# A change to a kernel

A Trainium2 kernel in raw Bass. Each change is traced through the code before it is run; then its result is given, and at the end why.

## The inputs

From the reference program:

~~~python
D_MODEL = 1024
BATCH = 1
SEQ = 1024
DEPTH = 1
CHUNK = 64
HEAD_DIM = 64
RWKV_WIDTH = D_MODEL // 2
RWKV_HEADS = RWKV_WIDTH // HEAD_DIM
ATTN_WIDTH = D_MODEL - RWKV_WIDTH
ATTN_HEADS = ATTN_WIDTH // HEAD_DIM
KV_HEADS = 2
GQA_GROUP = ATTN_HEADS // KV_HEADS
KV_WIDTH = KV_HEADS * HEAD_DIM
WINDOW = 128
WINDOW_CHUNKS = WINDOW // CHUNK
DECAY_LORA = 64
AAA_LORA = 64
GATE_LORA = 128
D_FF = -(-8 * D_MODEL // (3 * 256)) * 256
NORM_EPS = 1e-6
GN_EPS = 64e-5
L2_EPS = 1e-12
NEG_INF = -1e30
RWKV_IN_WIDTH = 3 * RWKV_WIDTH + DECAY_LORA + AAA_LORA + GATE_LORA
IN_WIDTH = RWKV_IN_WIDTH + ATTN_WIDTH + 2 * KV_WIDTH
kernel_name = "hybrid_rwkv7_swa_sink_alibi_block"
_drawn_inputs = setup_inputs
def setup_inputs(seed: int = 0) -> dict:
    key = jax.random.key(seed)
    ks = jax.random.split(key, 24)
    nrm = lambda k, shape, s: jax.random.normal(k, shape, jnp.float32) * s
    L = DEPTH
    return {
        "x": nrm(ks[0], (BATCH, SEQ, D_MODEL), 1.0),
        "norm_mix_g": 1.0 + nrm(ks[1], (L, D_MODEL), 0.02),
        "w_in": nrm(ks[2], (L, D_MODEL, IN_WIDTH), D_MODEL ** -0.5),
        "mu_shift": jax.random.uniform(ks[3], (L, RWKV_IN_WIDTH), jnp.float32),
        "w0": nrm(ks[4], (L, RWKV_WIDTH), 0.5),
        "w_up": nrm(ks[5], (L, DECAY_LORA, RWKV_WIDTH), DECAY_LORA ** -0.5),
        "a0": nrm(ks[6], (L, RWKV_WIDTH), 0.5),
        "a_up": nrm(ks[7], (L, AAA_LORA, RWKV_WIDTH), AAA_LORA ** -0.5),
        "g_up": nrm(ks[8], (L, GATE_LORA, RWKV_WIDTH), GATE_LORA ** -0.5),
        "k_k": 0.85 + nrm(ks[9], (L, RWKV_WIDTH), 0.05),
        "k_a": 1.0 + nrm(ks[10], (L, RWKV_WIDTH), 0.05),
        "r_k": nrm(ks[11], (L, RWKV_HEADS, HEAD_DIM), 0.1),
        "gn_g": 1.0 + nrm(ks[12], (L, RWKV_WIDTH), 0.02),
        "gn_b": nrm(ks[13], (L, RWKV_WIDTH), 0.02),
        "sinks": nrm(ks[14], (L, ATTN_HEADS), 1.0),
        "w_out": nrm(ks[15], (L, D_MODEL, D_MODEL), D_MODEL ** -0.5),
        "norm_ffn_g": 1.0 + nrm(ks[16], (L, D_MODEL), 0.02),
        "w_gate_up": nrm(ks[17], (L, D_MODEL, 2 * D_FF), D_MODEL ** -0.5),
        "w_down": nrm(ks[18], (L, D_FF, D_MODEL), D_FF ** -0.5),
        "norm_final_g": 1.0 + nrm(ks[19], (D_MODEL,), 0.02),
    }
def setup_inputs(seed=0):
    import zlib
    import numpy as np
    out = dict(_drawn_inputs(seed))
    spreads = {}
    factors = {'norm_mix_g': 3.053,
     'k_k': 36.311,
     'gn_g': 21.847,
     'gn_b': 21.98,
     'sinks': 25.272,
     'norm_ffn_g': 4.128,
     'norm_final_g': 8.056}
    for name, (base, spread) in spreads.items():
        noise = np.random.default_rng([zlib.crc32(name.encode()), seed]).standard_normal(out[name].shape)
        drawn = base * np.exp(spread * noise) if base else spread * noise
        out[name] = __import__('jax').numpy.asarray(drawn.astype(out[name].dtype))
    for name, factor in factors.items():
        out[name] = (out[name] * factor).astype(out[name].dtype)
    return out
~~~

## The kernel

This version passes the check below. Parts that the changes do not touch are left out, as marked.

~~~python
from contextlib import ExitStack
import numpy as np
import concourse.bass as bass
from concourse import mybir
ALU = mybir.AluOpType
ACT = mybir.ActivationFunctionType
AX_X = mybir.AxisListType.X
F32 = mybir.dt.float32
F32R = mybir.dt.float32r
U32 = mybir.dt.uint32
P = 128
T = 1024
D = 1024
NT = T // P
KD = D // P
HD = 64
H = 8
NP = H // 2
# ... lines 19 to 22 left out
FF = 2816
HALF = 512
GROUPS = [6, 8, 8]
PLAIN = 2
PAIRS = FF // P - PLAIN
BAND = 192
DECAY = float(np.exp(-0.5))
# ... lines 30 to 35 left out
R_MU, R_A0, R_KK, R_KA, R_RK, R_GG, R_GB, R_N1, R_N2, R_END = np.cumsum(
    [0, NRW, NP, NP, NP, NP, NP, NP, KD, KD]).tolist()
# ... lines 38 to 62 left out
def hybrid_block(nc, x_t, par_in, w_in, w0, w_up, a_up, g_up, sinks, w_out, w_gate_up, w_down, norm_final_g,
                 consts, bias_in, out):
    root = ExitStack()
    def sem(name):
        return root.enter_context(nc.semaphore(name))
    BASE = (nc.sbuf_base + 31) // 32 * 32
    K = 1024
    def at(name, kb, shape, dt=F32):
        return nc.alloc_sbuf_tensor_at(name, shape, dt, offset=BASE + int(kb * K))
# ... lines 72 to 74 left out
    x_dram = nc.dram_tensor("x1_scratch", (P, KD, T), F32, kind="Internal").ap()
    h_dram = nc.dram_tensor("hid_scratch", (FF // P, P, T), F32, kind="Internal").ap()
    d_i = nc.dram_tensor("inv_scratch", (64 * (16 * P + 16),), F32, kind="Internal").ap()
    with root:
# ... lines 79 to 112 left out
            def result(self, eng, job, t):
                b = self.bank_of[job]
                eng.wait_ge(full[b], self.before(job, t) + 1)
                return bank[b]
            def emptied(self, eng, job, t):
                eng.wait_ge(free[self.bank_of[job]], self.before(job, t) + 1)
            def read(self, ins, job):
                ins.then_inc(free[self.bank_of[job]], 1)
        class Order:
            def __init__(self, eng, name):
                self.eng, self.sem, self.n, self.turn, self.per = eng, sem(name), 0, 0, 0
            def __call__(self, ins):
                ins.then_inc(self.sem, 1)
                self.n += 1
                self.eng.wait_ge(self.sem, self.turn + self.n)
            def tile(self, t, per):
                assert self.per in (0, per) and (not self.per or self.n == self.origin + per)
                if not self.per:
                    self.origin, self.per = self.n, per
                self.turn, self.n = t * per, self.origin
            def leave(self, tiles):
                assert self.n == self.origin + self.per
                self.n, self.turn, self.per = self.origin + self.per * tiles, 0, 0
        cst = at("cst", 0, [P, C_END])
        par = at("par", 7.0625, [P, R_END])
# ... lines 138 to 185 left out
        S, Sn = at("S", 142, [P, NP, P]), at("Sn", 144, [P, NP, P])
# ... lines 187 to 192 left out
        LA, LV, LM, LY = (at(n, kb, [64, w]) for n, kb, w in (("LA", 197, 320), ("LV", 198.5, 320), ("LM", 200, 512),
# ... lines 194 to 196 left out
        x1 = at("x1", 72, [P, KD, T])
        RING2 = 104
        x1hi, x1lo = at("x1hi", 128, [P, KD, T], F32R), at("x1lo", 160, [P, KD, T], F32R)
        xsq = at("xsq", 192, [P, 2, T])
# ... lines 201 to 207 stand in the diff
        sum1, sum2, land_c = at("sum1", 100, [P, HALF]), at("sum2", 102, [P, HALF]), at("land_c", 100, [P, 2, HALF])
        raw_a = at("raw_a", 104, [P, 4, HALF])
        strips = at("strips", 128, [P, 4, 2, HALF])
        raw_b = at("raw_b", 160, [P, 4, 2, HALF])[:, :, 1, :]
        p1 = [strips[:, i, 1, :] for i in range(2)]
        p5, sum4 = (strips[:, i, 1, :] for i in (2, 3))
# ... lines 214 to 226 left out
        class Layer:
# ... lines 228 to 235 left out
            def load(self, sp, s, turn, tile, rows=0, first=False):
                if not first:
                    sp.wait_ge(self.ring.lo_ready, 2 * turn + (2 * self.t0 + s - 1))
                sp.dma_start(self.ring.raw[:, s, 0:self.kt, :],
                             self.view[bass.ds(tile, 1), :, rows:rows + self.kt, :].rearrange("o p k c -> (o p) k c")
                             ).then_inc(self.ring.landed[s], 16)
            def split_hi(self, act, s, turn, first=False):
                act.wait_ge(self.ring.landed[s], 16 * turn + (16 * self.t0 + 16))
                if isinstance(turn, int) and turn == self.first and self.follows is not None:
                    self.follows.J.result(act, f"{s}1", turn - 1)
                elif isinstance(turn, int) and turn == 0 and self.prev is not None:
                    self.prev.J.result(act, f"{s}1", self.prev.n - 1)
                elif not first:
                    act.wait_ge(full[self.J.bank_of[f"{s}1"]], self.J.before(f"{s}1", turn))
                act.activation(self.ring.hi[:, s, 0:self.kt, :], self.ring.raw[:, s, 0:self.kt, :], ACT.Copy
                               ).then_inc(self.ring.hi_ready, 1)
            def split_lo(self, dve, s, turn):
                dve.wait_ge(self.ring.hi_ready, 2 * turn + (2 * self.t0 + s + 1))
                dve.tensor_tensor(self.ring.lo[:, s, 0:self.kt, :], self.ring.raw[:, s, 0:self.kt, :],
                                  self.ring.hi[:, s, 0:self.kt, :].bitcast(F32), ALU.subtract
                                  ).then_inc(self.ring.lo_ready, 1)
# ... lines 257 to 273 left out
            def some(self, pe, s, half, turn, ahi, alo, ks, low, high, ready):
                if low == 0:
                    pe.wait_ge(self.ring.lo_ready, 2 * turn + (2 * self.t0 + s + 1))
                    self.J.claim(pe, f"{s}{half}", turn)
                c = slice(half * HALF, half * HALF + HALF)
                for n in range(low, high):
                    if s == half == 0:
                        ready(n)
                    for i, (wpart, apart) in enumerate(((self.ring.hi, ahi), (self.ring.hi, alo), (self.ring.lo, ahi))):
                        mm = pe.matmul(bank[self.J.bank_of[f"{s}{half}"]][:, :], wpart[:, s, ks[n], :], apart[:, ks[n], c],
                                       start=n == 0 and i == 0, stop=n == len(ks) - 1 and i == 2)
                if high == len(ks):
                    self.J.done(mm, f"{s}{half}")
# ... lines 287 to 297 left out
        ring1, ring2 = Ring("ring1", RING1), Ring("ring2", RING2)
# ... lines 299 to 350 left out
        def stage1_tensor(pe):
            def ready(k):
# ... lines 353 to 391 left out
        def stage1_vector(dve):
            dve.memset(small[:, 32:33], EPS).then_inc(s_c0, 1)
            dve.wait_ge(s_par, 16)
            def low(k):
                dve.wait_ge(s_hh, k + 1)
                dve.scalar_tensor_tensor(hlo[:, k, :], xin[:, k, :], par[:, R_N1 + k:R_N1 + k + 1],
                                         hhi[:, k, :].bitcast(F32), ALU.mult, ALU.subtract).then_inc(s_hl, 1)
# ... lines 399 to 428 left out
            for n in range(2):
# ... lines 430 to 436 stand in the diff
        s_zd = sem("s_zd")
        s_rnx, s_tm, s_gm = sem("s4_rnx"), sem("s4_tm"), sem("s4_gm")
        s_sqr, s_nrm, s_root, s_rn, s_prod = (sem(f"s4_{n}") for n in ("sq", "nrm", "root", "rn", "prod"))
# ... lines 440 to 606 left out
        def stage2_tensor(pe):
# ... lines 608 to 616 left out
            def sums(p):
                if p == 0:
                    VT.claim(pe, "ss", 0)
                pe.wait_ge(s_sqr, p + 1)
                for t in range(NT):
                    mm = pe.matmul(bank[7][:, 8 * t + 2 * p:8 * t + 2 * p + 2], sq[:, t * P:(t + 1) * P],
                                   cst[:, C_PAIR:C_PAIR + 2], start=t == 0 and p == 0, stop=t == NT - 1 and p == NP - 1,
                                   skip_group_check=True)
                mm.then_inc(s_ssp, 1) if p < NP - 1 else VT.done(mm, "ss")
# ... lines 626 to 637 left out
            def last_turns(turn, s, half):
# ... lines 639 to 644 left out
                elif 6 <= n <= 9:
                    if n == 6:
                        pe.wait_ge(s_wd, 1)
                        pe.wait_ge(s_wup, 32)
                        pe.wait_ge(s_z2, 4)
                    decay(2 * n - 12, 2 * n - 11)
            for turn in range(nsh, NIN // 2):
# ... lines 652 to 658 stand in the diff
                 [(f"sc{p}", p) for p in range(NP)] + [("rn", 0), ("g", 7), ("bs", 1)])
# ... lines 660 to 834 left out
        def stage3_vector(dve):
# ... lines 836 to 841 left out
            def body(t, live, more):
# ... lines 843 to 851 left out
                if more:
                    sc = sb[(t + 1) % 2]
                    if t >= 1:
                        A.result(dve, f"pt{NP - 1}", t - 1)
                    for p in range(NP):
                        b = A.result(dve, f"sc{p}", t)
                        ins = dve.scalar_tensor_tensor(sc[:, 2 * p:2 * p + 2, :],
# ... lines 859 to 894 left out
        class Plan:
# ... lines 896 to 907 left out
            def result(self, eng, job, t):
                b, n = self.at[job, t]
                eng.wait_ge(full[b], n + 1)
                return bank[b]
            def bank(self, job, t):
                return bank[self.at[job, t][0]]
            def emptied(self, eng, job, t):
                b, n = self.at[job, t]
                eng.wait_ge(free[b], n + 1)
            def read(self, ins, job, t):
                ins.then_inc(free[self.at[job, t][0]], 1)
        def plan_cum(t):
            return [("cum0", t, 1), ("cum1", t, 7)] if t < NT else []
        def plan_next(t):
            return ([("bt", t, 0), ("kt", t, 3)] if t < NT - 1 else []) + (
                [("k2", t, 1), ("k3", t, 7)] if t < NT else [])
# ... lines 924 to 933 stand in the diff
            order5 += [("R", t, 0), ("O", t, 5), ("U", t, 2)]
            order5 += ([("S", t, 3)] if t < NT - 1 else []) + plan_k(t + 1) + plan_next(t + 1) + plan_b(t + 2)
        C = Plan(order5 + [("ot", NT - 1, 7)])
        OUT = Layer(ring2, w_out, KD, KD // 2)
        s_m, s_mlo, s_xr = sem("s_mhi"), sem("s_mlo"), sem("s_xr")
# ... lines 939 to 960 left out
        def exponentials(act, t, *js):
            for j in js:
# ... lines 963 to 970 left out
                ins = act.activation(einv[:, c, :], v[:, :, 1:P + 1], ACT.Exp, scale=DECAY)
# ... lines 972 to 1244 left out
        def stage5_vector(dve):
# ... lines 1246 to 1269 left out
            def lanes(t):
# ... lines 1271 to 1295 left out
                for w, count in ((4, 2), (8, 1)):
# ... lines 1297 to 1306 left out
                    for o, cu, sq_ in at_:
                        ins = dve.tensor_reduce(block(LV, o + w, w), cube(cu, w), AX_X, ALU.add)
# ... lines 1309 to 1332 left out
            for t in range(NT):
                last = t == NT - 1
# ... lines 1335 to 1354 left out
                if not last:
# ... lines 1356 to 1358 left out
                    for e in range(2):
                        r = slice(HD * e, HD * e + HD)
                        ins = dve.tensor_tensor(Sn[r, :, r], b[r, :].rearrange("p (a n) -> p a n", a=NP)[:, :, r],
# ... lines 1362 to 1369 left out
                ins = dve.tensor_tensor(oc[:, :, :], o, mean.unsqueeze(2).to_broadcast([P, H, HD]), ALU.subtract)
# ... lines 1371 to 1382 left out
        s_x1, s_xsq, s_x1hi, s_x1lo, s_acc, s_dg2 = (sem(f"s6_{n}") for n in ("x1", "xsq", "x1hi", "x1lo", "acc", "diag"))
        N2 = Jobs([("col", 4), ("rs0", 4), ("rs1", 5)])
        N2.end(1)
        def layer_of(b):
# ... lines 1387 to 1392 stand in the diff
            C.result(sp, "y21", NT - 1)
# ... lines 1394 to 1396 left out
            sp.dma_start(x1[:, 4:8, :], x_t[:, 4:8, :]).then_inc(s_xr, 16)
            for s in range(2):
                OUT.load(sp, s, 1, 2 + s)
            for k in range(KD):
                s = k % 2
                if k + 4 < KD:
                    OUT.load(sp, s, (k + 4) // 2, k + 4)
# ... lines 1404 to 1410 stand in the diff
                    OUT.products(pe, s, turn, mhi, mlo)
# ... lines 1412 to 1429 left out
        def stage6_scalar(act):
# ... lines 1431 to 1436 stand in the diff
                act.wait_ge(s_mlo, KD)
                act.activation(x1hi[:, k, :], x1[:, k, :], ACT.Copy, scale=par[:, R_N2 + k:R_N2 + k + 1]).then_inc(s_x1hi, 1)
# ... lines 1439 to 1448 stand in the diff
                b = N2.result(act, f"rs{half}", 0)
                N2.read(act.activation(rsb2[:, half * HALF:(half + 1) * HALF], b[:, :], ACT.Copy), f"rs{half}")
        def stage6_vector(dve):
# ... lines 1452 to 1459 left out
            for k in range(KD):
# ... lines 1461 to 1464 left out
                for half in range(2):
# ... lines 1466 to 1469 left out
                    dve.sem_inc(s_x1, 1)
                if k >= 2:
                    add_squares(k - 1)
                dve.wait_ge(s_x1hi, k + 1)
# ... lines 1474 to 1493 stand in the diff
        gu_order, slot, place, parts = [], {}, {}, {}
        for i, j in enumerate(("p1", "p6", "p5", "p2", "p7", "p3", "p4")):
# ... lines 1496 to 1506 left out
        for n in range(PAIRS):
# ... lines 1508 to 1518 stand in the diff
            if (j, n) in parts:
                eng.wait_ge(s_part, parts[j, n] + 1)
# ... lines 1521 to 1528 left out
        def landing(f):
            g = group_of(f)
# ... lines 1531 to 1537 stand in the diff
            return sum(landing(g)[0] == i for g in range(f))
        def stage7_sync(sp):
            for s in range(2):
                GUC.load(sp, s, 1, 1 + s * FF // P)
            def load(n):
                for s in range(2):
                    f = n + PLAIN
                    sp.dma_start(raw_tiles(n)[:, 2 * s:2 * s + 2, :],
                                 w_gate_up[f + s * FF // P, :, :, :].rearrange("p (a k) c -> p a (k c)", a=2)
                                 ).then_inc(s_raw[n % 2], 16)
# ... lines 1548 to 1559 stand in the diff
            spill(0)
            GUC.J.result(sp, "11", 1)
            load(1)
            spill(1)
            for n in range(PAIRS):
                sp.wait_ge(s_alo, place["p4", n] + 1)
                if n + 2 < PAIRS:
# ... lines 1567 to 1578 stand in the diff
            for k in range(KD - 1):
                sp.dma_start(x1[:, k, :], x_dram[:, k, :]).then_inc(s_xr2[k // 4], 16)
            spill(PAIRS - 1 + PLAIN)
            sp.wait_ge(s_hl7, GROUPS[0])
# ... lines 1583 to 1612 stand in the diff
                    pool.wait_ge(s_alo, place["p3", n - 1] + 1)
                else:
                    pool.wait_ge(s_tlo, 4)
                pool.tensor_tensor(sum1[:, :], r[:, 2, :], r[:, 3, :], ALU.add).then_inc(s_sums, 1)
                pool.wait_ge(s_sums, 4 * n + 1)
                pool.tensor_tensor(sum2[:, :], sum1[:, :], r[:, 0, :], ALU.subtract).then_inc(s_sums, 1)
                pool.tensor_tensor(r[:, 2, :], r[:, 0, :], r[:, 2, :], ALU.subtract).then_inc(s_sums, 1)
                if n == 0:
# ... lines 1621 to 1649 stand in the diff
                if j in ("p1", "p2", "p4"):
                    act.wait_ge(s_raw[n % 2], 32 * (n // 2) + 32)
                else:
                    act.wait_ge(s_sums, 4 * n + {"p5": 1, "p6": 2, "p7": 3, "p3": 4}[j])
                if n == 0:
                    act.wait_ge(s_tlo, 4)
                act.activation(ahi[:, slot[j], :], weight_part(j, n), ACT.Copy).then_inc(s_ahi, 1)
            def hidden_high(f):
                g = group_of(f)
                i, src = landing(f)
                if g == 0:
# ... lines 1661 to 1680 stand in the diff
                high(j, 0)
            def keep_p1(n):
# ... lines 1683 to 1685 left out
                act.activation(p1[n % 2], V.bank("X", n)[:, :], ACT.Copy).then_inc(s_p1, 1)
# ... lines 1687 to 1689 left out
            for n in range(PAIRS):
                more = n + 1 < PAIRS
# ... lines 1692 to 1710 stand in the diff
                    high("p3", n + 1)
# ... lines 1712 to 1715 left out
                if more:
                    if n + 2 < PAIRS:
                        high("p1", n + 2)
                    high("p4", n + 1)
                else:
# ... lines 1721 to 1737 stand in the diff
            def gate(f):
                for half, c in enumerate((lows, highs)):
                    b = GUC.J.result(dve, f"0{half}", f)
                    if f:
                        dve.wait_ge(s_sil, 2 * f - 1 + half)
                    GUC.J.read(dve.tensor_tensor(gat[half][:, :], b[:, :], rsb2[:, c], ALU.mult), f"0{half}")
# ... lines 1744 to 1760 stand in the diff
                                  ).then_inc(s_alo, 1)
            def hidden_low(f):
                g = group_of(f)
                dve.wait_ge(s_hh7, f + 1)
                hi, lo = (m[:, f - first_of[g], :].rearrange("p (a n) -> p a n", a=2) for m in HID[g])
# ... lines 1766 to 1785 stand in the diff
                dve.wait_ge(s_sil, 2 * f)
                dve.tensor_tensor(gat[1][:, :], y, p1[n % 2], ALU.add).then_inc(s_u2, 1)
                low("p4", n)
# ... lines 1789 to 1795 stand in the diff
                V.emptied(dve, "X", n)
                dve.sem_inc(s_gat, 1)
                if more:
                    low("p5", n + 1)
# ... lines 1800 to 1828 stand in the diff
                    hidden_low(4)
                    hidden_low(5)
# ... lines 1831 to 1856 stand in the diff
            for s in range(2):
                GUC.products(pe, s, 1, x1hi, x1lo)
# ... lines 1859 to 1892 left out
            for gi, layer in enumerate(DN):
# ... lines 1894 to 1909 stand in the diff
                first_half_tensor(pe, 4 * s)
                DN[-1].products(pe, s, DN[-1].n - 1, *HID[-1])
        s_gf, s_sq8, s_sum, s_rms, s_inv, s_fa, s_fb, s_out = (
            sem(f"s8_{n}") for n in ("gain", "sq", "sum", "rms", "inv", "fin_a", "fin_b", "out"))
        FA = Jobs([(f"{n}", 4 + n) for n in range(4)])
# ... lines 1915 to 1929 stand in the diff
        def first_half_vector(dve, t0):
# ... lines 1931 to 1935 left out
        def stage8_sync(sp):
            DN[-2].J.result(sp, "11", DN[-2].n - 1)
            sp.dma_start(gfin[:, :], norm_final_g.unsqueeze(0).to_broadcast([P, D])).then_inc(s_gf, 16)
            for t in range(NT):
                sp.wait_ge(s_fa, t + 1)
                sp.wait_ge(s_fb, t + 1)
# ... lines 1942 to 1950 stand in the diff
        def stage8_scalar(act):
# ... lines 1952 to 1954 left out
            def root(n):
                c = slice(4 * n, 4 * n + 4)
                act.wait_ge(s_sum, n + 1)
                act.activation(st[:, 2, c], st[:, 2, c], ACT.Sqrt, bias=small[:, 32:33], scale=1.0 / D).then_inc(s_rms, 1)
# ... lines 1959 to 2009 left out
def by_tiles(w):
    rows, cols = w.shape
    return np.ascontiguousarray(w.reshape(rows // P, P, cols // P, P).transpose(2, 1, 0, 3))
def packed(inputs):
    a = {name: np.asarray(v) for name, v in inputs.items()}
    rows = [a[n][0].reshape(-1, P) for n in ("mu_shift", "a0", "k_k", "k_a", "r_k", "gn_g", "gn_b", "norm_mix_g",
# ... lines 2016 to 2022 left out
def kernel(**inputs):
# ... lines 2024 to 2028 left out
    given.update(consts=constants(), alibi=alibi())
    for name, a in given.items():
        arrays[f"in_{name}"] = a
        args.append(nc.dram_tensor(f"in_{name}", a.shape, mybir.dt.from_np(a.dtype), kind="ExternalInput").ap())
    args.append(nc.dram_tensor("out_0", (1, T, D), F32, kind="ExternalOutput").ap())
# ... lines 2034 to 2036 left out
~~~

## The check

Each version is built for the chip and then run in the instruction-level simulator with its race detector on. The run must end, and the outputs must be finite and agree with the reference within bounds. A version can fail by a data race, a semaphore race, a deadlock, NaN or inf, wrong values, a read of memory that it has not written, or a refusal by the build. The simulator fills memory that was never written with NaN and refuses most reads of bytes that still belong to an earlier tile.

## Change 1, to the kernel above

~~~diff
--- before.py
+++ after.py
@@ -201,7 +201,8 @@
         dg2 = at("dg2", 192, [P, NT, P])
         rsb2 = at("rsb2", 200, [P, T])
         rms2 = small[:, 48:56]
-        sil, hid, land = at("sil", 192, [P, T]), at("hid", 196, [P, T]), at("land", 192, [P, 3, T])
+        sil, land = at("sil", 192, [P, T]), at("land", 192, [P, 2, T])
+        hid = [at("hid0", 124, [P, T]), at("hid1", 196, [P, T])]
         gat = [at("gat0", 5.0625, [P, HALF]), at("gat1", 204, [P, HALF])]
         thi, tlo = at("thi", 8, [P, 4, 4, HALF], F32R), at("tlo", 40, [P, 4, 4, HALF], F32R)
         ahi, alo = at("ahi", 72, [P, 7, HALF], F32R), at("alo", 86, [P, 7, HALF], F32R)
@@ -430,7 +431,7 @@
                 b = JR.result(dve, f"rs{n}", 0)
                 JR.read(dve.tensor_copy(rsb[:, n * HALF:(n + 1) * HALF], b[:, :]), f"rs{n}")
             JR.emptied(dve, "rs1", 0)
-        s_shift, s_praw, s_att, s_z2, s_ks = sem("s_shift"), sem("s_praw"), sem("s_att"), sem("s_z2"), sem("s_ks")
+        s_shift, s_att, s_z2, s_ks = sem("s_shift"), sem("s_att"), sem("s_z2"), sem("s_ks")
         s_wd, s_gd, s_ssp = sem("s_wd"), sem("s_gd"), sem("s_ssp")
         s_aup, s_wup, s_gup, s_sgo, s_vd = sem("s_aup"), sem("s_wup"), sem("s_gup"), sem("s_sgo"), sem("s_vd")
         s_sgd = [sem("s_sgd0"), sem("s_sgd1")]
@@ -652,7 +653,7 @@
                 for s in range(2):
                     IN.products(pe, s, turn, hhi, hlo, after=lambda half: last_turns(turn, s, half))
         s_bias, s_snk, s_zp = sem("s_bias"), sem("s_snk"), sem("s_zp")
-        s_q, s_st, s_sc, s_mx, s_pe, s_pn, s_pv = (sem(f"s3_{n}") for n in ("q", "v", "sc", "mx", "exp", "norm", "pv"))
+        s_q, s_st, s_mx, s_pe, s_pn, s_pv = (sem(f"s3_{n}") for n in ("q", "v", "mx", "exp", "norm", "pv"))
         B = Jobs([(f"a{n}", (4 + n) % 8) for n in range(8)])
         B.end(1)
         A = Jobs([(f"pt{p}", 4 + p % 2) for p in range(NP)] + [("pv", 6)],
@@ -924,10 +925,10 @@
         def plan_k(t):
             return [("k0", t, 4), ("k1", t, 6)] if t < NT else []
         def plan_b(t):
-            return [("b0", t, 4), ("b1", t, 6), ("b2", t, 1), ("b3", t, 7)] if t < NT else []
+            return [("b0", t, 4), ("b1", t, 6), ("b2", t, 2), ("b3", t, 5)] if t < NT else []
         order5 = plan_cum(0) + plan_b(0) + plan_cum(1) + plan_k(0) + plan_next(0) + plan_b(1)
         for t in range(NT):
-            order5 += [("xa0", t, 2), ("xa1", t, 5), ("t10", t, 0), ("t11", t, 6), ("y10", t, 4), ("y11", t, 5)]
+            order5 += [("xa0", t, 1), ("xa1", t, 7), ("t10", t, 0), ("t11", t, 6), ("y10", t, 4), ("y11", t, 5)]
             order5 += [("ot", t - 1, 7)] if t else []
             order5 += [("x10", t, 2), ("x11", t, 3)] + plan_cum(t + 2)
             order5 += [("t20", t, 0), ("t21", t, 6), ("y20", t, 4), ("y21", t, 5)]
@@ -1387,6 +1388,20 @@
             return OUT if b < KD else following[0]
         def turn_of(b):
             return b % KD // 2
+        def moved_high(act, i, n, strip):
+            act.wait_ge(s_tb, n)
+            act.activation(thi[:, i, :, :], strip, ACT.Copy).then_inc(s_thi, 1)
+        def moved_low(dve, i, n, strip):
+            dve.wait_ge(s_thi, n)
+            dve.tensor_tensor(tlo[:, i, :, :], strip, thi[:, i, :, :].bitcast(F32), ALU.subtract).then_inc(s_tlo, 1)
+        def block_sums(dve, k0, k1):
+            a, b = x1[:, k0:k1, 0:HALF], x1[:, k0:k1, HALF:T]
+            c, d = x1[:, 4 + k0:4 + k1, 0:HALF], x1[:, 4 + k0:4 + k1, HALF:T]
+            dve.wait_ge(s_xscale, 4 + k1)
+            dve.tensor_tensor(b, d, b, ALU.subtract).then_inc(s_tb, 1)
+            dve.tensor_tensor(d, d, a, ALU.subtract).then_inc(s_tb, 1)
+            dve.wait_ge(s_tb, 6 if k0 else 3)
+            dve.tensor_tensor(c, c, d, ALU.subtract).then_inc(s_tb, 1)
         def stage6_sync(sp):
             C.result(sp, "b3", NT - 1)
             sp.dma_start(x1[:, 0:4, :], x_t[:, 0:4, :]).then_inc(s_xr, 16)
@@ -1404,7 +1419,7 @@
                 elif k + 4 < KD + 2:
                     GUC.load(sp, s, 0, s * FF // P)
                 sp.wait_ge(s_x1, 2 * k + 2)
-                sp.dma_start(x_dram[:, k, :], x1[:, k, :]).then_inc(s_xs[k // 4], 16)
+                sp.dma_start(x_dram[:, k, :], x1[:, k, :]).then_inc(s_xs[k], 16)
         def stage6_tensor(pe):
             for turn in range(1, OUT.n):
                 for s in range(2):
@@ -1431,6 +1446,10 @@
             act.wait_ge(s_mix, NT)
             for n in range(4, KD):
                 mix_high(act, n)
+            def scaled(k):
+                act.wait_ge(s_xs[k], 16)
+                act.wait_ge(s_x1lo, k + 1)
+                act.activation(x1[:, k, :], x1[:, k, :], ACT.Copy, scale=par[:, R_N2 + k:R_N2 + k + 1]).then_inc(s_xscale, 1)
             for k in range(KD):
                 layer_of(k + 2).split_hi(act, k % 2, turn_of(k + 2))
                 act.wait_ge(s_x1, 2 * k + 2)
@@ -1439,10 +1458,12 @@
                 if k >= 2:
                     act.wait_ge(s_acc, k - 1)
                 act.activation(xsq[:, k % 2, :], x1[:, k, :], ACT.Square).then_inc(s_xsq, 1)
-            for k in range(KD):
-                act.wait_ge(s_xs[k // 4], 64)
-                act.wait_ge(s_x1lo, k + 1)
-                act.activation(x1[:, k, :], x1[:, k, :], ACT.Copy, scale=par[:, R_N2 + k:R_N2 + k + 1]).then_inc(s_xscale, 1)
+                if k >= 2:
+                    scaled(k - 2)
+            scaled(KD - 2)
+            OUT.J.result(act, "11", OUT.n - 1)
+            moved_high(act, 1, 1, x1[:, 0:4, 0:HALF])
+            scaled(KD - 1)
             b = N2.result(act, "col", 0)
             N2.read(act.activation(rms2, b[:, 0:NT], ACT.Sqrt, bias=small[:, 32:33], scale=1.0 / D), "col")
             for half in range(2):
@@ -1474,20 +1495,28 @@
                 dve.scalar_tensor_tensor(x1lo[:, k, :], x1[:, k, :], par[:, R_N2 + k:R_N2 + k + 1],
                                          x1hi[:, k, :].bitcast(F32), ALU.mult, ALU.subtract).then_inc(s_x1lo, 1)
             add_squares(KD - 1)
+            dve.wait_ge(s_xscale, 4)
+            dve.tensor_tensor(x1[:, 0:4, 0:HALF], x1[:, 0:4, HALF:T], x1[:, 0:4, 0:HALF], ALU.subtract).then_inc(s_tb, 1)
+            dve.wait_ge(s_tb, 1)
+            block_sums(dve, 0, 3)
+            moved_low(dve, 1, 1, x1[:, 0:4, 0:HALF])
             N2.emptied(dve, "col", 0)
             dve.reciprocal(rms2, rms2).then_inc(s_dg2, 1)
             dve.wait_ge(s_dg2, 1)
             dve.wait_ge(s_acc, KD - 1)
             for t in range(NT):
                 dve.tensor_scalar(dg2[:, t, :], ident, rms2[:, t:t + 1], None, ALU.mult).then_inc(s_dg2, 1)
-        s_gat, s_sil, s_hida, s_hidb, s_spill, s_hh7, s_hl7 = (
-            sem(f"s7_{n}") for n in ("gat", "sil", "hid_a", "hid_b", "spill", "hh", "hl"))
-        s_xs, s_xscale, s_tb, s_thi, s_tlo = [sem("s7_x1spill0"), sem("s7_x1spill1")], sem("s7_x1scaled"), sem("s7_tb"), sem(
-            "s7_thi"), sem("s7_tlo")
+            block_sums(dve, 3, 4)
+        s_gat, s_sil, s_hida, s_hidb, s_hh7, s_hl7 = (
+            sem(f"s7_{n}") for n in ("gat", "sil", "hid_a", "hid_b", "hh", "hl"))
+        s_spill = [sem("s7_spill0"), sem("s7_spill1")]
+        s_xs, s_xscale = [sem(f"s7_x1spill{i}") for i in range(KD)], sem("s7_x1scaled")
+        s_tb, s_thi, s_tlo = (sem(f"s7_{n}") for n in ("tb", "thi", "tlo"))
         s_raw, s_sums, s_ahi, s_alo, s_part = [sem("s7_raw0"), sem("s7_raw1")], sem("s7_sums"), sem("s7_ahi"), sem(
             "s7_alo"), sem("s7_part")
-        s_p1, s_p5, s_u2, s_u3, s_c22 = (sem(f"s7_{n}") for n in ("p1", "p5", "u2", "u3", "c22"))
-        s_land = [sem(f"s7_land{i}") for i in range(6)]
+        s_p1, s_p5, s_u2, s_u3 = (sem(f"s7_{n}") for n in ("p1", "p5", "u2", "u3"))
+        s_c22, s_added = sem("s7_c22"), sem("s7_added")
+        s_land = [sem(f"s7_land{i}") for i in range(5)]
         s_xr2 = [sem("s7_x1back0"), sem("s7_x1back1")]
         GUC = Layer(ring2, w_gate_up, KD, PLAIN, prev=OUT)
         following = {0: GUC}
@@ -1508,11 +1537,18 @@
             gu_order += [(name, n, b + 4 * (n % 2 == 0)) for b, name in enumerate(("X", "Y", "Z"))]
         V = Plan(gu_order)
         CHAIN = {"p1": "X", "p2": "X", "p6": "Y", "p7": "Y", "p4": "Y", "p5": "Z", "p3": "Z"}
-        DN, f0 = [], 0
-        for gi, G in enumerate(GROUPS):
-            DN.append(Layer(ring2, w_down, G, KD // 2, banks=(0, 1, 2, 3) if gi else (4, 5, 6, 7), prev=DN[-1] if gi else GUC))
+        DN0 = Layer(ring2, w_down, GROUPS[0], 1, banks=(4, 5, 6, 7), prev=GUC)
+        DN = [Layer(ring2, w_down, GROUPS[0], KD // 2 - 1, DN0)]
+        for G in GROUPS[1:]:
+            DN.append(Layer(ring2, w_down, G, KD // 2, prev=DN[-1]))
         first_of = [sum(GROUPS[:gi]) for gi in range(len(GROUPS) + 1)]
         HID = [(mhi, mlo), (x1hi, x1lo), (mhi, mlo)]
+        def hid_of(f):
+            return hid[1] if f < PLAIN else hid[f % 2]
+        def down(gi, turn):
+            return DN0 if gi == turn == 0 else DN[gi]
+        def spilled(eng, f):
+            eng.wait_ge(s_spill[f % 2], 16 * (f // 2) + 16)
         def group_of(f):
             return next(gi for gi in range(len(GROUPS)) if f < first_of[gi + 1])
         def product_done(eng, j, n):
@@ -1531,7 +1567,7 @@
             if g == 0:
                 i = f % 3
                 return i, (land_c[:, :, :] if i == 2 else raw_b[:, 2 * i:2 * i + 2, :])
-            i = (f - first_of[1]) % 3
+            i = (f - first_of[1]) % 2
             return 3 + i, land[:, i, :].rearrange("p (a n) -> p a n", a=2)
         def landed_before(f):
             i = landing(f)[0]
@@ -1548,12 +1584,12 @@
             def spill(f):
                 sp.wait_ge(s_hida, f + 1)
                 sp.wait_ge(s_hidb, f + 1)
-                sp.dma_start(h_dram[f, :, :], hid[:, :]).then_inc(s_spill, 16)
+                sp.dma_start(h_dram[f, :, :], hid_of(f)[:, :]).then_inc(s_spill[f % 2], 16)
             def land_hidden(f):
                 i, dst = landing(f)
-                sp.wait_ge(s_spill, 16 * f + 16)
+                spilled(sp, f)
                 if landed_before(f):
-                    sp.wait_ge(s_hl7, f - 2)
+                    sp.wait_ge(s_hl7, f - (2 if group_of(f) == 0 else 1))
                 sp.dma_start(dst, h_dram[f, :, :].rearrange("p (a n) -> p a n", a=2)).then_inc(s_land[i], 16)
             sp.wait_ge(ring2.lo_ready, 2 * (GUC.t0 + 1) + 2)
             load(0)
@@ -1567,12 +1603,12 @@
                     load(n + 2)
                 elif n + 1 < PAIRS:
                     for s in range(2):
-                        DN[0].load(sp, s, 0, s, rows=0)
-                else:
+                        DN0.load(sp, s, 0, s, rows=0)
+                if n:
+                    spill(n - 1 + PLAIN)
+                if n + 1 == PAIRS:
                     for f in range(3):
                         land_hidden(f)
-                if n:
-                    spill(n - 1 + PLAIN)
             for f in range(3, GROUPS[0]):
                 land_hidden(f)
             V.result(sp, "Y", PAIRS - 1)
@@ -1583,30 +1619,20 @@
             sp.dma_start(x1[:, KD - 1, :], x_dram[:, KD - 1, :]).then_inc(s_xr2[1], 16)
             for gi, layer in enumerate(DN):
                 more = gi + 1 < len(DN)
-                for turn in range(layer.n):
+                for turn in range(KD // 2):
                     for s in range(2):
-                        if turn + 1 < layer.n:
+                        if turn + 1 < KD // 2:
                             layer.load(sp, s, turn + 1, 2 * (turn + 1) + s, rows=first_of[gi])
                         elif more:
                             DN[gi + 1].load(sp, s, 0, s, rows=first_of[gi + 1])
                     if more:
                         f = first_of[gi + 1]
                         if gi == 0 and turn == 0:
-                            sp.wait_ge(s_spill, 16 * FF // P)
-                        for i in range(2 * turn + 3 if turn else 0, min(2 * turn + 5, GROUPS[gi + 1])):
+                            spilled(sp, FF // P - 1)
+                        for i in range(2 * turn + 2 if turn else 0, min(2 * turn + 4, GROUPS[gi + 1])):
                             land_hidden(f + i)
         def stage7_gpsimd(pool):
-            a, b, c, d = x1[:, 0:4, 0:HALF], x1[:, 0:4, HALF:T], x1[:, 4:8, 0:HALF], x1[:, 4:8, HALF:T]
-            pool.wait_ge(s_xscale, 4)
-            pool.tensor_tensor(a, b, a, ALU.subtract).then_inc(s_tb, 1)
-            pool.wait_ge(s_xscale, KD)
-            pool.wait_ge(s_tb, 1)
-            pool.tensor_tensor(b, d, b, ALU.subtract).then_inc(s_tb, 1)
-            pool.wait_ge(s_tb, 2)
-            pool.tensor_tensor(d, d, a, ALU.subtract).then_inc(s_tb, 1)
-            pool.wait_ge(s_tb, 3)
-            pool.tensor_tensor(c, c, d, ALU.subtract).then_inc(s_tb, 1)
-            def sums(n):
+            for n in range(PAIRS):
                 r = raw_tiles(n)
                 pool.wait_ge(s_raw[n % 2], 32 * (n // 2) + 32)
                 if n:
@@ -1621,29 +1647,12 @@
                     GUC.J.result(pool, "11", 1)
                 pool.wait_ge(s_sums, 4 * n + 2)
                 pool.tensor_tensor(sum4, r[:, 1, :], sum2[:, :], ALU.subtract).then_inc(s_sums, 1)
-            high = slice(HALF, T)
-            sums(0)
-            sums(1)
-            for n in range(PAIRS):
-                pool.wait_ge(s_u3, n + 1)
-                pool.wait_ge(s_p5, n + 1)
-                pool.tensor_tensor(hid[:, high], hid[:, high], p5, ALU.add).then_inc(s_c22, 1)
-                pool.wait_ge(s_c22, 2 * n + 1)
-                pool.tensor_tensor(hid[:, high], hid[:, high], rsb2[:, high], ALU.mult).then_inc(s_c22, 1)
-                pool.wait_ge(s_c22, 2 * n + 2)
-                pool.wait_ge(s_sil, 2 * (n + PLAIN) + 2)
-                pool.tensor_tensor(hid[:, high], hid[:, high], sil[:, high], ALU.mult).then_inc(s_hidb, 1)
-                if n + 2 < PAIRS:
-                    sums(n + 2)
         def stage7_scalar(act):
             def silu(f, half):
                 act.wait_ge(s_gat, 2 * f + half + 1)
                 if f:
                     act.wait_ge(s_hidb if half else s_hida, f)
                 act.activation(sil[:, half * HALF:(half + 1) * HALF], gat[half][:, :], ACT.Silu).then_inc(s_sil, 1)
-            def moved_high(i, n, strip):
-                act.wait_ge(s_tb, n)
-                act.activation(thi[:, i, :, :], strip, ACT.Copy).then_inc(s_thi, 1)
             def high(j, n):
                 if n:
                     product_done(act, j, n - 1)
@@ -1661,20 +1670,19 @@
                     product_done(act, ("p6", "p5", "p7")[f // 2], PAIRS - 1)
                 elif f == first_of[1]:
                     act.wait_ge(s_hl7, GROUPS[0])
-                    act.wait_ge(s_spill, 16 * FF // P)
+                    spilled(act, FF // P - 1)
                 elif f == first_of[2]:
                     DN[0].J.result(act, "11", DN[0].n - 1)
                 act.wait_ge(s_land[i], 16 * landed_before(f) + 16)
                 act.activation(HID[g][0][:, f - first_of[g], :].rearrange("p (a n) -> p a n", a=2), src, ACT.Copy
                                ).then_inc(s_hh7, 1)
+            moved_high(act, 0, 6, x1[:, 4:8, HALF:T])
             for half in range(2):
                 silu(0, half)
             GUC.split_hi(act, 0, 1)
-            moved_high(1, 1, x1[:, 0:4, 0:HALF])
-            moved_high(2, 2, x1[:, 0:4, HALF:T])
+            moved_high(act, 2, 5, x1[:, 0:4, HALF:T])
             GUC.split_hi(act, 1, 1)
-            moved_high(0, 3, x1[:, 4:8, HALF:T])
-            moved_high(3, 4, x1[:, 4:8, 0:HALF])
+            moved_high(act, 3, 7, x1[:, 4:8, 0:HALF])
             for half in range(2):
                 silu(1, half)
             for j in ("p1", "p6", "p5", "p2", "p7", "p3"):
@@ -1692,19 +1700,19 @@
                 if more:
                     high("p6", n + 1)
                 else:
-                    DN[0].split_hi(act, 0, 0)
+                    DN0.split_hi(act, 0, 0)
                     hidden_high(0)
                     hidden_high(1)
                 product_done(act, "p5", n)
                 if n:
-                    act.wait_ge(s_c22, 2 * n - 1)
+                    act.wait_ge(s_c22, n)
                 act.activation(p5, V.bank("Z", n)[:, :], ACT.Copy).then_inc(s_p5, 1)
                 if more:
                     high("p5", n + 1)
                     high("p2", n + 1)
                 else:
                     hidden_high(2)
-                    DN[0].split_hi(act, 1, 0)
+                    DN0.split_hi(act, 1, 0)
                 silu(n + PLAIN, 0)
                 if more:
                     high("p7", n + 1)
@@ -1721,17 +1729,16 @@
                     hidden_high(4)
                     hidden_high(5)
             for gi, layer in enumerate(DN):
-                for turn in range(layer.n):
+                for turn in range(KD // 2):
                     if gi + 1 < len(DN):
                         for i in range(2 * turn, 2 * turn + 2):
                             hidden_high(first_of[gi + 1] + i)
                     for s in range(2):
-                        if turn + 1 < layer.n:
+                        if turn + 1 < KD // 2:
                             layer.split_hi(act, s, turn + 1)
                         elif gi + 1 < len(DN):
                             DN[gi + 1].split_hi(act, s, 0)
         def stage7_vector(dve):
-            order = Order(dve, "gu_order")
             N2.emptied(dve, "rs0", 0)
             N2.emptied(dve, "rs1", 0)
             lows, highs = slice(0, HALF), slice(HALF, T)
@@ -1744,17 +1751,14 @@
                     GUC.J.emptied(dve, f"0{half}", f)
                     dve.sem_inc(s_gat, 1)
             def up_(f):
+                if f:
+                    spilled(dve, f - 1)
                 for half, c in enumerate((lows, highs)):
                     b = GUC.J.result(dve, f"1{half}", f)
-                    if f:
-                        dve.wait_ge(s_spill, 16 * f)
-                    GUC.J.read(dve.tensor_tensor(hid[:, c], b[:, :], rsb2[:, c], ALU.mult), f"1{half}")
+                    dve.wait_ge(s_sil, 2 * f + half + 1)
+                    GUC.J.read(dve.tensor_tensor(hid_of(f)[:, c], b[:, :], sil[:, c], ALU.mult), f"1{half}")
                     GUC.J.emptied(dve, f"1{half}", f)
-                    dve.wait_ge(s_sil, 2 * f + half + 1)
-                    dve.tensor_tensor(hid[:, c], hid[:, c], sil[:, c], ALU.mult).then_inc(s_hidb if half else s_hida, 1)
-            def moved_low(i, n, strip):
-                dve.wait_ge(s_thi, n)
-                dve.tensor_tensor(tlo[:, i, :, :], strip, thi[:, i, :, :].bitcast(F32), ALU.subtract).then_inc(s_tlo, 1)
+                    dve.sem_inc(s_hidb if half else s_hida, 1)
             def low(j, n):
                 dve.wait_ge(s_ahi, place[j, n] + 1)
                 dve.tensor_tensor(alo[:, slot[j], :], weight_part(j, n), ahi[:, slot[j], :].bitcast(F32), ALU.subtract
@@ -1766,20 +1770,22 @@
                 dve.tensor_tensor(lo, landing(f)[1], hi.bitcast(F32), ALU.subtract).then_inc(s_hl7, 1)
             gate(0)
             GUC.split_lo(dve, 0, 1)
-            moved_low(1, 1, x1[:, 0:4, 0:HALF])
-            moved_low(2, 2, x1[:, 0:4, HALF:T])
+            moved_low(dve, 0, 2, x1[:, 4:8, HALF:T])
             up_(0)
+            moved_low(dve, 2, 3, x1[:, 0:4, HALF:T])
             GUC.split_lo(dve, 1, 1)
-            moved_low(0, 3, x1[:, 4:8, HALF:T])
-            moved_low(3, 4, x1[:, 4:8, 0:HALF])
+            moved_low(dve, 3, 4, x1[:, 4:8, 0:HALF])
+            dve.wait_ge(s_tlo, 4)
             gate(1)
-            for j in ("p1", "p6", "p5", "p2", "p7"):
+            for j in ("p1", "p6", "p5", "p2"):
                 low(j, 0)
             up_(1)
+            low("p7", 0)
             low("p3", 0)
             low("p1", 1)
             for n in range(PAIRS):
                 f, more = n + PLAIN, n + 1 < PAIRS
+                h = hid_of(f)
                 x, y, z = (V.bank(name, n)[:, :] for name in ("X", "Y", "Z"))
                 product_done(dve, "p6", n)
                 dve.wait_ge(s_p1, n + 1)
@@ -1789,7 +1795,7 @@
                 if more:
                     low("p6", n + 1)
                 else:
-                    DN[0].split_lo(dve, 0, 0)
+                    DN0.split_lo(dve, 0, 0)
                     hidden_low(0)
                 product_done(dve, "p2", n)
                 V.read(dve.tensor_tensor(gat[0][:, :], x, rsb2[:, lows], ALU.mult), "X", n)
@@ -1800,29 +1806,36 @@
                 else:
                     hidden_low(1)
                 product_done(dve, "p7", n)
-                dve.wait_ge(s_spill, 16 * f)
-                dve.tensor_tensor(hid[:, highs], y, p1[n % 2], ALU.add).then_inc(s_u3, 1)
+                if f > PLAIN:
+                    spilled(dve, f - 2)
+                dve.tensor_tensor(h[:, highs], y, p1[n % 2], ALU.add).then_inc(s_u3, 1)
                 if more:
                     low("p2", n + 1)
-                else:
+                dve.wait_ge(s_u3, n + 1)
+                dve.wait_ge(s_p5, n + 1)
+                dve.tensor_tensor(h[:, highs], h[:, highs], p5, ALU.add).then_inc(s_c22, 1)
+                if not more:
                     hidden_low(2)
                 product_done(dve, "p3", n)
                 dve.wait_ge(s_u2, n + 1)
                 V.read(dve.tensor_tensor(gat[1][:, :], z, gat[1][:, :], ALU.add), "Z", n)
+                if more:
+                    low("p7", n + 1)
                 V.emptied(dve, "Z", n)
                 dve.tensor_tensor(gat[1][:, :], gat[1][:, :], rsb2[:, highs], ALU.mult).then_inc(s_gat, 1)
                 if more:
-                    low("p7", n + 1)
                     low("p3", n + 1)
                 else:
-                    DN[0].split_lo(dve, 1, 0)
+                    spilled(dve, f - 1)
+                    DN0.split_lo(dve, 1, 0)
                     hidden_low(3)
                 product_done(dve, "p4", n)
-                V.read(dve.tensor_tensor(hid[:, lows], y, p1[n % 2], ALU.add), "Y", n)
+                V.read(dve.tensor_tensor(h[:, lows], y, p1[n % 2], ALU.add), "Y", n)
+                dve.wait_ge(s_sil, 2 * f + 2)
+                dve.wait_ge(s_c22, n + 1)
+                dve.tensor_tensor(h[:, highs], h[:, highs], sil[:, highs], ALU.mult).then_inc(s_hidb, 1)
                 V.emptied(dve, "Y", n)
-                order(dve.tensor_tensor(hid[:, lows], hid[:, lows], rsb2[:, lows], ALU.mult))
-                dve.wait_ge(s_sil, 2 * f + 1)
-                dve.tensor_tensor(hid[:, lows], hid[:, lows], sil[:, lows], ALU.mult).then_inc(s_hida, 1)
+                dve.tensor_tensor(h[:, lows], h[:, lows], sil[:, lows], ALU.mult).then_inc(s_hida, 1)
                 if n + 2 < PAIRS:
                     low("p1", n + 2)
                 elif not more:
@@ -1831,26 +1844,30 @@
             def add(layer, s, turn):
                 for half in range(2):
                     b = layer.J.result(dve, f"{s}{half}", turn)
-                    v = x1[:, 2 * turn + s, half * HALF:(half + 1) * HALF]
-                    layer.J.read(dve.tensor_tensor(v, b[:, :], v, ALU.add), f"{s}{half}")
-            for gi, layer in enumerate(DN):
+                    c = slice(half * HALF, (half + 1) * HALF)
+                    v, tmp = x1[:, 2 * turn + s, c], gat[half][:, :]
+                    layer.J.read(dve.tensor_tensor(tmp, b[:, :], rsb2[:, c], ALU.mult), f"{s}{half}")
+                    layer.J.emptied(dve, f"{s}{half}", turn)
+                    ins = dve.tensor_tensor(v, tmp, v, ALU.add)
+                    ins.then_inc(s_added, 1)
+            for gi in range(len(DN)):
                 last = gi + 1 == len(DN)
-                for turn in range(layer.n):
+                for turn in range(KD // 2):
+                    layer = down(gi, turn)
                     if not last:
                         for i in range(2 * turn, 2 * turn + 2):
                             hidden_low(first_of[gi + 1] + i)
                     if gi == 0 and turn % 2 == 0:
                         dve.wait_ge(s_xr2[turn // 2], 64)
                     for s in range(2):
-                        if turn + 1 < layer.n:
-                            layer.split_lo(dve, s, turn + 1)
+                        if turn + 1 < KD // 2:
+                            DN[gi].split_lo(dve, s, turn + 1)
                         elif last:
                             first_half_vector(dve, 4 * s)
                         else:
                             DN[gi + 1].split_lo(dve, s, 0)
                         if gi:
-                            for half in range(2):
-                                DN[gi - 1].J.emptied(dve, f"{s}{half}", turn)
+                            dve.wait_ge(s_added, 2 * KD * (gi - 1) + 4 * turn + 2 * s + 2)
                         add(layer, s, turn)
         def stage7_tensor(pe):
             GUC.products_late(pe, 0, x1hi, x1lo, lambda k: pe.wait_ge(s_x1lo, k + 1), norm2_tensor(pe))
@@ -1894,16 +1911,15 @@
                 hi, lo = HID[gi]
                 def ready(k):
                     pe.wait_ge(s_hl7, first_of[gi] + k + 1)
-                last = gi + 1 == len(DN)
                 if gi == 0:
                     for k in range(layer.kt):
                         for s in range(2):
                             for half in range(2):
-                                layer.some(pe, s, half, 0, hi, lo, range(layer.kt), k, k + 1, ready)
+                                DN0.some(pe, s, half, 0, hi, lo, range(layer.kt), k, k + 1, ready)
                 else:
                     for s in range(2):
                         layer.products(pe, s, 0, hi, lo, ready if s == 0 else None)
-                for turn in range(1, layer.n - last):
+                for turn in range(1, KD // 2 - (gi + 1 == len(DN))):
                     for s in range(2):
                         layer.products(pe, s, turn, hi, lo)
             for s in range(2):
@@ -1915,15 +1931,12 @@
         FA.end(2)
         FB = Jobs([(f"{n}", (4 + n) % 8) for n in range(NT)])
         FB.end(1)
-        DNL = DN[-1]
         def by_tokens(pe, b, g, t):
             for k in range(4):
                 mm = pe.transpose(b[:, k * P:(k + 1) * P], x1[:, 4 * g + k, t * P:(t + 1) * P], ident)
             return mm
         def first_half_tensor(pe, t0):
-            for s in range(2):
-                for h in range(2):
-                    DNL.J.emptied(pe, f"{s}{h}", 1)
+            pe.wait_ge(s_added, 2 * KD * (len(GROUPS) - 1) + KD)
             for n in range(4):
                 b = FA.claim(pe, f"{n}", t0 // 4)
                 FA.done(by_tokens(pe, b, 0, t0 + n), f"{n}")
@@ -1942,9 +1955,7 @@
                 sp.dma_start(out[0, t * P:(t + 1) * P, :], fin[:, t, :]).then_inc(s_out, 16)
             sp.wait_ge(s_out, 16 * NT)
         def stage8_tensor(pe):
-            for s in range(2):
-                for h in range(2):
-                    DNL.J.emptied(pe, f"{s}{h}", DNL.n - 1)
+            pe.wait_ge(s_added, 2 * KD * len(GROUPS))
             for t in range(NT):
                 b = FB.claim(pe, f"{t}", 0)
                 FB.done(by_tokens(pe, b, 1, t), f"{t}")
~~~

### Trace

1. Hunks in order.
- SBUF map: `land` shrinks to 192..200 KiB; `hid` becomes two tiles, 124..128 and 196..200.
- `s_praw`, `s_sc` go.
- Stage 5 plan: `b2`/`b3` move to banks 2/5, `xa0`/`xa1` to 1/7.
- Stage 6: x1 spills get one semaphore per `k`, `scaled` moves into the loop, and the x1 strip subtractions move from gpsimd to vector.
- Stage 7: `s_spill` splits by parity, `DN0` is split off, the landing ring has 2 slots, the rsb2 factor moves to the down output, and the highs of hid move to vector.
- Stage 8: waits use `s_added`.

2. Bytes. `rsb2` is 200..204 and must now live until the last `add`. Old `land` ended at 204; the new one ends at 200, so rsb2 survives. `sil` 192..196 and `hid1` 196..200 are disjoint. `hid0` lies in the last 4 KiB before 128. With RING2 at 104 and three 8 KiB parts, that would be slot 1 of the ring's third part, consistent with `lo`; the Ring class is left out.

3. Does hid0 meet a live `lo` slot 1? Its first write is f=2. `up_(1)` on the same queue has already waited for `GUC.J.result(dve, "11", 1)`, so the matmuls reading that slot are finished. Its last contents are f=20, and `spilled(dve, f - 1)` with f=21 precedes `DN0.split_lo(dve, 1, 0)`. Closed.

4. Stage 5 banks. At the end of turn t, bank 2 goes U(t), b2(t+2), x10(t+1); bank 5 goes O(t), b3(t+2), y11(t+1); bank 1 goes k2(t+1), xa0(t+1); bank 7 goes k3(t+1), xa1(t+1). b0 and b1 were already required to be empty before y10 and t11. b3 must now be empty before y11 and needs O(t) read, which xa1(t+1) needed before. Could the reader of b2/b3 stand behind x10, or the O read behind b3? The reader lines are left out. No printed line shows such a cycle.

5. x1 scaling. `scaled(k-2)` waits `s_xs[k-2] >= 16` (one DMA per semaphore) and `s_x1lo >= k-1`. At k=2, the spill of block 0 needs `s_x1 >= 2` and sync's load of block 4, which needs the low split of block 2; its high split is at scalar k=0. At k=7 block 5 is scaled; sync iteration 5 first loads GUC block 9, whose slot was split earlier. Square(k) precedes scaled(k) on the same strict FIFO queue. No circle.

6. Strip arithmetic. `a = b - a` gives tb 1 and is waited for. `block_sums(0,3)` waits `s_xscale >= 7`; `b = d - b` gives 2, `d = d - a` 3, a wait for 3, then `c = c - d` 4. `block_sums(3,4)` waits xscale 8, gives 5 and 6, waits 6, gives 7. The high moves wait 1 (a), 6 (d), 5 (b), 7 (c), each after its strip's last write. Is writing d after `b = d - b` read it a hazard with no wait? It is write-after-read on one engine; the Trainium skill describes VectorE's queue as strict FIFO, and its measured stale cases are reads after writes. The later instruction likely streams its reads and writes after the earlier one's reads. Likely closed.

7. Early thi. `moved_high(act, 1, 1, ...)` writes thi[:,1] at 16..24. If mhi shares those bytes, `OUT.J.result(act, "11", OUT.n - 1)` covers the last OUT matmul. tlo follows through `s_thi >= 1`. The thi order 1,0,2,3 agrees with vector waits 1,2,3,4. Vector reaches tb 1 after `add_squares(7)`, whose square scalar has already issued; block_sums(0,3) needs only scaled(6), issued before moved_high. dg2 precedes block_sums(3,4), so rs0/rs1 do not hang on it.

8. alo at 86..100 lies over x1: `dve.wait_ge(s_tlo, 4)` precedes any `low`. Pool's sum1 also waits for tlo 4. Pool's later trips wait `place["p3", n-1]`, after all readers of the sums.

9. Spill semaphores. For f=2, `up_(1)` has waited spilled(0); for f=3 `spilled(1)`; for f=21 `spilled(19)`. Each parity has one DMA in flight, so 16*(f//2)+16 names one increment sequence. Availability: spilled(f-2)=n is issued in sync trip n-1 after p4 of n-1, done in vector trip n-1. For n=19, spill(20) is issued after `low("p4",19)`, which precedes the wait for spilled(20), and needs s_hida 21 from trip 18.

10. Last trip, n=19. Scalar does hidden_high(0) and (1), then p5. Landings 0..2 need p4(19) and spill(20), both behind vector. Vector hidden_low(0), (1), then `s_p5 >= 20` is met after hidden_high(1). hidden_low(2) follows hidden_high(2). Landing 5 needs hl7 3. `spill(21)` precedes the final x1 block, whose wait for hl7 6 is met by hidden_low(5) afterwards. No cycle.

11. Highs of hid: `s_u3 >= n+1` and `s_p5 >= n+1` before the p5 addition; c22 n+1 and sil 2f+2 before the product. Scalar's rewrite of p5 waits `s_c22 >= n`. Lows wait through `V.emptied`. The alo order p1,p6,p5,p2,p7,p3,p4 stays. `up_` increments hida after the emptied wait, so the write is complete.

12. Values: hid loses rsb2, a per-token factor on columns. `add` multiplies the down result by `rsb2[:, c]`, which is linear and equal. tmp is awaited through `J.emptied`. The x1 read-after-write uses `2 * KD * (gi-1) + 4*turn + 2*s + 2`: gi=1, turn 0, s 0 gives 2; gi=2, turn 3, s 1 gives 16+12+2+2=32, exactly. Stage 8 waits 40 and 48, matching 16 per group.

13. Landing ring of two: f lands when `s_hl7 >= f - 1`, so f-2 is consumed. Turn 0 lands 6..9, of which 8 needs hl7 7; turn 1 lands 10, 11; turn 2 12, 13. Group 1 starts after spilled(21), so sil and hid1 are free. Five semaphores for indices 0..4 suffice.

14. DN0 uses banks 4..7, while V's last pair n=19 uses 0..2. DN[0] runs turns 1..3 with DN0 as fifth argument. The constructor is left out; `self.follows` and `self.first` in `split_hi` match a continuation. Whether `n` counts absolutely is unseen. Semaphores grow by six for s_xs, one for s_spill and one for s_added, and drop four; the total cannot be formed.

15. Forecast: a pass. The riskiest new access is hid0 over ring2's slot 1, closed by `up_(1)`'s result wait and `spilled(dve, f - 1)`. What remains is the unseen stage 5 readers and Layer constructor.

Verdict before the run: it passes the check (chance of passing: 80 in 100).

### Result

The version passed the check. It also gave the right result on a Trainium2 chip.

## Why change 1 passed

A near version failed with a data race:

~~~text
RaceCondition: Single-core race (core 0)
READ(x1_117) without proper synchronization with prior op WRITE(x1_117) which is DVE instruction #1190, but this READ is only synchronized with DVE instructions through #1189.
Prior Instruction I-12304 : DVE TensorTensor wait:S[bank_free3]>=58 out=[dt.float32@x1_117_set+7680:[[8192, 128], [1, 512]]] in=[dt.float32@gat1_128_set:[[512, 128], [1, 512]], dt.float32@x1_117_set+7680:[[8192, 128], [1, 512]]] op=AluOpType.add  update:S[s7_added]++1
[cut]
~~~

From that version to this one:

~~~diff
--- before.py
+++ after.py
@@ -1932,5 +1932,4 @@
         FB = Jobs([(f"{n}", (4 + n) % 8) for n in range(NT)])
         FB.end(1)
-        DNL = DN[-1]
         def by_tokens(pe, b, g, t):
             for k in range(4):
@@ -1938,7 +1937,5 @@
             return mm
         def first_half_tensor(pe, t0):
-            for s in range(2):
-                for h in range(2):
-                    DNL.J.emptied(pe, f"{s}{h}", 1)
+            pe.wait_ge(s_added, 2 * KD * (len(GROUPS) - 1) + KD)
             for n in range(4):
                 b = FA.claim(pe, f"{n}", t0 // 4)
@@ -1959,7 +1956,5 @@
             sp.wait_ge(s_out, 16 * NT)
         def stage8_tensor(pe):
-            for s in range(2):
-                for h in range(2):
-                    DNL.J.emptied(pe, f"{s}{h}", DNL.n - 1)
+            pe.wait_ge(s_added, 2 * KD * len(GROUPS))
             for t in range(NT):
                 b = FB.claim(pe, f"{t}", 0)
~~~

The easiest place to break is the new two-step `add`. Before the change one instruction wrote `x1` and freed the bank (`layer.J.read(dve.tensor_tensor(v, b[:, :], v, ALU.add), ...)`), so `DNL.J.emptied` also meant that `x1` was written. Now `J.read` frees the bank on the multiply into `tmp`; `x1` is written one instruction later, which increments only `s_added`.

The near version kept the bank waits. Its message fits: the prior write waits `bank_free3>=58`, reads `gat1`, and writes `x1` at +7680 = 7·1024 + 512, block 7, upper half, the last `add`. The reader was ordered through #1189, likely the multiply, but not #1190. It is likely a transpose in `stage8_tensor`, since `by_tokens(pe, b, 1, t)` reads blocks 4 to 7; the message does not name it.

Here `pe.wait_ge(s_added, 2 * KD * len(GROUPS))` is 48, all 3·16 additions. `first_half_tensor` waits 32 + 8 = 40, the additions through block 3 of the last group.

The rule, that a wait covers only work up to the instruction that increments its semaphore, comes from the code and the message; the Trainium skill's PSUM page says engine-attached updates fire on completion.

The trace in hindsight. Step 12 decided it: it recounted `s_added` as 16 per group, 40 and 48, the two waits that the near version lacked. It did not spell out that the bank's release now precedes the `x1` write. One line of step 9 is too general: for n=1, `spill(1)` is issued before sync's loop, not in trip 0, which skips its spill under `if n:`; that is earlier, so the conclusion holds. Steps 3 (`Ring`), 4 (stage 5 readers), 7 (`mhi` bytes) and 14 (`Layer`) rested on left-out lines. The simulator pass settles those doubts for the check; the chip run separately gave the right result.

To carry over. When a fused read-and-accumulate out of PSUM is split into a copy and a later add, check every consumer of the accumulated tile that waited on the bank's release: what it waits on must cover the add, as `s_added` does here.
